# A change to a kernel

A Trainium2 kernel in raw Bass. Each change is traced through the code before it is run; then its result is given, and at the end why.

## The inputs

From the reference program:

~~~python
D_MODEL = 1024
BATCH = 1
SEQ = 1024
DEPTH = 1
N_ATTN_HEADS = 8
HEAD_DIM = 64
ATTN_WIDTH = N_ATTN_HEADS * HEAD_DIM
CONV_GROUPS = 8
CONV_WIDTH = 512
CONV_K = 3
D_FF = 4 * D_MODEL
PLE_DIM = 256
Q_BLOCK = 128
EPS = 1e-6
SPLIT_SIZES = (ATTN_WIDTH, ATTN_WIDTH, ATTN_WIDTH, CONV_WIDTH, CONV_WIDTH, CONV_WIDTH, D_MODEL, D_MODEL)
SPLIT_POINTS = tuple(int(v) for v in np.cumsum(SPLIT_SIZES)[:-1])
D_IN = sum(SPLIT_SIZES)
DEPTH_2 = 2
N_MEM = 256
BLOCK_Q = 128
MIX_WIDTH = D_MODEL
MEM_WIDTH = D_MODEL // 4
MAIN_WIDTH = MIX_WIDTH - MEM_WIDTH
MEM_HEADS = 4
MEM_DIM = MEM_WIDTH // MEM_HEADS
MLA_V = 64
MLA_HEADS = MAIN_WIDTH // MLA_V
MLA_NOPE = 64
MLA_ROPE = 32
MLA_QK = MLA_NOPE + MLA_ROPE
Q_LORA = 384
KV_LORA = 256
ROPE_THETA = 10000.0
MAX_POS_OFFSET = 4096
FOX_DIM = 64
FOX_HEADS = MAIN_WIDTH // FOX_DIM
N_A = (DEPTH_2 + 1) // 2
N_B = DEPTH_2 // 2
A_IN = Q_LORA + KV_LORA + MLA_ROPE + MEM_WIDTH + MIX_WIDTH
_drawn_inputs = setup_inputs
def setup_inputs(seed=0):
    out = dict(first_inputs(seed))
    for name, value in second_inputs(seed + 1).items():
        if name != "x":
            out[name + "_2"] = value
    return out
def setup_inputs(seed=0):
    import zlib
    import numpy as np
    out = dict(_drawn_inputs(seed))
    spreads = {}
    factors = {'g_ple': 8.0,
     'norm_pre_2': 5.145,
     'norm_post_2': 7.744,
     'mem_norm_2': 8.0,
     'q_norm_a_2': 8.0,
     'kv_norm_a_2': 8.0}
    for name, (base, spread) in spreads.items():
        noise = np.random.default_rng([zlib.crc32(name.encode()), seed]).standard_normal(out[name].shape)
        drawn = base * np.exp(spread * noise) if base else spread * noise
        out[name] = __import__('jax').numpy.asarray(drawn.astype(out[name].dtype))
    for name, factor in factors.items():
        out[name] = (out[name] * factor).astype(out[name].dtype)
    return out
~~~

## The kernel

This version passes the check below. Parts that the changes do not touch are left out, as marked.

~~~python
from contextlib import ExitStack
import numpy as np
import concourse.bass as bass
from concourse import mybir
F32 = mybir.dt.float32
F32R = mybir.dt.float32r
I32 = mybir.dt.int32
ALU = mybir.AluOpType
ACT = mybir.ActivationFunctionType
AX = mybir.AxisListType
P = 128
S = 1024
D = 1024
KT = D // P
HALF = 512
N_MEM = 256
# ... lines 17 to 29 left out
C_ID, C_ONE, C_TRI, C_REST = 0, 128, 256, 384
# ... lines 31 to 36 left out
V_PRE, V_POST, V_MLP, V_POSTMLP, V_PLE = 0, 8, 16, 24, 32
# ... lines 38 to 48 left out
class Tally:
# ... lines 50 to 53 left out
    def take(self, what, k=1):
        before = self.now(what)
        self.counts[what if isinstance(what, str) else id(what)] = before + k
        return before
    def next(self, what, k=1):
        return self.take(what, k) + k
def program(nc, wall, vecs, consts, xt, pt, memt, pos, spill_x, spill_o, spill_out, spill_gate, out):
    ctx = ExitStack()
    def sb(name, shape, dt):
        return ctx.enter_context(nc.sbuf_tensor(name, shape, dt))
    def sem(name):
        return ctx.enter_context(nc.semaphore(name))
# ... lines 66 to 71 left out
    zero_r = sb("zero_r", [P, P], F32R)
# ... lines 73 to 77 left out
    with nc.sbuf_tensor("xold_t", [P, KT, S], F32) as xold_t, nc.sbuf_tensor("z_t", [P, KT, S], F32) as z_t:
# ... lines 79 to 86 left out
    hh = sb("hh", [P, KT, S], F32R)
    hl = sb("hl", [P, KT, S], F32R)
# ... lines 89 to 92 left out
    def at(unit, name, shape, dt, extra=0):
        with ExitStack() as s:
            if unit or extra:
                s.enter_context(nc.sbuf_tensor(name + "_below", [P, unit * UNIT // 4 + extra // 4], F32))
            t = s.enter_context(nc.sbuf_tensor(name, shape, dt))
        return t
    assert region + UNITS * UNIT <= nc.sbuf_usable_end, (region, nc.sbuf_usable_end)
    gate_t = z_t
    ident, ones = con[:, C_ID:C_ID + P], con[:, C_ONE:C_ONE + P]
    x_t = at(0, "x_t", [P, KT, S], F32)
    y_t = at(8, "y_t", [P, KT, S], F32)
    sq = [at(24 + i, f"sq{i}", [P, S], F32) for i in range(2)]
    acc = at(26, "acc", [P, S], F32)
# ... lines 106 to 119 left out
    o_h, o_l = o_all[:, 0, :, :], o_all[:, 1, :, :]
    c_h, c_l = at(8, "c_h", [P, 4, S], F32R), at(12, "c_l", [P, 4, S], F32R)
    cc = at(16, "cc", [P, S], F32)
    cu = at(17, "cu", [P, 2 + S], F32)
    cv = at(19, "cv", [P, S], F32)
    mix_t = at(16, "mix_t", [P, KT, S], F32)
    ga, gc = at(24, "ga", [P, S], F32), at(25, "gc", [P, S], F32)
    f_h = [at(16 + 2 * i, f"f_h{i}", [P, 2, S], F32R) for i in range(2)]
    f_l = [at(20 + 2 * i, f"f_l{i}", [P, 2, S], F32R) for i in range(2)]
    row_sb = at(26, "row_sb", [P, S], F32)
# ... lines 130 to 140 stand in the diff
    vm_l = [at(19 + 2 * i, f"vm_l{i}", [P, 2, 2 * P], F32R, 2048) for i in range(2)]
    prob = [[at(16, "prob00", [P, S], F32), at(17, "prob01", [P, S], F32)],
            [at(22, "prob10", [P, S], F32), at(23, "prob11", [P, S], F32)]]
    pt_h = [at(24 + i, f"pt_h{i}", [P, HALF], F32R) for i in range(2)]
    pt_l = [at(24 + i, f"pt_l{i}", [P, HALF], F32R, 2048) for i in range(2)]
    ot = at(26, "ot", [P, S], F32)
    cq_t, ckv_t = at(3, "cq_t", [P, 3, S], F32), at(6, "ckv_t", [P, 2, S], F32)
    cq_h, cq_l = at(0, "cq_h", [P, 3, S], F32R), at(8, "cq_l", [P, 3, S], F32R)
    ckv_h, ckv_l = at(11, "ckv_h", [P, 2, S], F32R), at(13, "ckv_l", [P, 2, S], F32R)
# ... lines 150 to 174 left out
    ps = ctx.enter_context(nc.psum_tensor("ps", [P, 2, S], F32))
    aux = ctx.enter_context(nc.psum_tensor("aux", [P, 2, HALF], F32))
    row = aux[:, :, :].rearrange("p a b -> p (a b)")
    ob = ctx.enter_context(nc.psum_tensor("ob", [P, 2, HALF], F32))
    init_in, p_in, m_in, pos_in, xold_in = map(sem, ("init_in", "p_in", "m_in", "pos_in", "xold_in"))
    x_in = [sem(f"x_in{k}") for k in range(KT)]
    raw_in, out_in = [sem(f"raw_in{i}") for i in range(2)], [sem(f"out_in{i}") for i in range(4)]
    ot_out, spill_done, end_out = map(sem, ("ot_out", "spill_done", "end_out"))
    w_high, w_split, slab_begun, work_done = map(sem, ("w_high", "w_split", "slab_begun", "work_done"))
    work_free = [sem(f"work_free{i}") for i in range(2)]
    act_end, dve_end, act_chain, dve_chain = map(sem, ("act_end", "dve_end", "act_chain", "dve_chain"))
    const_ready = sem("const_ready")
    high_ready, tile_ready, tile_split = map(sem, ("high_ready", "tile_ready", "tile_split"))
    sq_ready, sq_used, rt_ready, rs_ready = map(sem, ("sq_ready", "sq_used", "rt_ready", "rs_ready"))
    msq_ready, macc_ready, mstat_done = map(sem, ("msq_ready", "macc_ready", "mstat_done"))
    nt_ready, nh_ready, norm_ready = map(sem, ("nt_ready", "nh_ready", "norm_ready"))
    upd_ready, final_ready = map(sem, ("upd_ready", "final_ready"))
    ln_ready, sp_ready, sph_ready, spl_ready = map(sem, ("ln_ready", "sp_ready", "sph_ready", "spl_ready"))
    tri_done, d_ready, pwh_ready, pwl_ready = map(sem, ("tri_done", "d_ready", "pwh_ready", "pwl_ready"))
    av_done, oh_ready, o_ready = map(sem, ("av_done", "oh_ready", "o_ready"))
    abs_ready, ea_ready, pw_ready, rest_done = map(sem, ("abs_ready", "ea_ready", "pw_ready", "rest_done"))
    z_done, z_free, piece_done, piece_free = map(sem, ("z_done", "z_free", "piece_done", "piece_free"))
    op_left, o_in = map(sem, ("op_left", "o_in"))
# ... lines 198 to 204 stand in the diff
    q_done, kv_done, vt_done = map(sem, ("q_done", "kv_done", "vt_done"))
    qh_ready, ql_ready, kvf_ready, kh_ready, kl_ready, vh_ready, vl_ready = \
        map(sem, ("qh_ready", "ql_ready", "kvf_ready", "kh_ready", "kl_ready", "vh_ready", "vl_ready"))
    fox_ready, fpiece_done, fpiece_free = map(sem, ("fox_ready", "fpiece_done", "fpiece_free"))
    fq_ready, fk_ready, fbias_ready, fqx_ready, fkx_ready, fvh_ready, fvl_ready = \
        map(sem, ("fq_ready", "fk_ready", "fbias_ready", "fqx_ready", "fkx_ready", "fvh_ready", "fvl_ready"))
    gate_out, gate_in = [sem(f"gate_out{i}") for i in range(2)], sem("gate_in")
    silu_ready = sem("silu_ready")
    block = ctx.enter_context(nc.Block())
    def barrier(eng, t, me):
        eng.drain().then_inc(me, 1)
        n = t.next("end")
# ... lines 217 to 282 left out
    def _(sp):
        sp.dma_start(con[:], consts).then_inc(init_in, 16)
        sp.dma_start(vec[:], vecs).then_inc(init_in, 16)
        for k in range(KT):
            sp.dma_start(x_t[:, k, :], xt[k * P:(k + 1) * P, :]).then_inc(x_in[k], 16)
# ... lines 288 to 296 left out
        for k in range(KT):
            sp.wait_ge(final_ready, k + 1)
            sp.dma_start(out[k * P:(k + 1) * P, :], x_t[:, k, :]).then_inc(end_out, 16)
        sp.wait_ge(end_out, 16 * KT)
    @block.gpsimd
    def _(pool):
        def split(s, slab_words):
            loaded, begun, high = slab_words
            pool.wait_ge(raw_in[s], loaded)
            if begun is not None:
                pool.wait_ge(slab_begun, begun)
            pool.tensor_tensor(wh[:, s, :, :], raw[:, s, :, :], ones.unsqueeze(1).broadcast_to([P, KT, P]), ALU.mult).then_inc(w_high, 1)
            pool.wait_ge(w_high, high)
            pool.tensor_tensor(wl[:, s, :, :], raw[:, s, :, :], wh[:, s, :, :].bitcast(F32), ALU.subtract).then_inc(w_split, 1)
# ... lines 311 to 319 left out
    def _(pe):
        t = Tally()
        def work():
            w = t.take("work")
            if w >= 2:
                pe.wait_ge(work_free[w % 2], w // 2)
            return w, w % 2
        def evacuated(w):
            pe.wait_ge(work_free[w % 2], w // 2 + 1)
# ... lines 329 to 333 left out
        def proj(w, sl, ks, rh, rl, n=S, ready=None):
            halves = [(a, min(a + HALF, n)) for a in range(0, n, HALF)]
            for i, k in enumerate(ks):
                if ready:
                    ready(i)
                for j, (lw, r) in enumerate(((wh, rh), (wh, rl), (wl, rh))):
                    for a, b in halves:
                        m = pe.matmul(ps[:, w, a:b], lw[:, sl, k, :], r[:, i, a:b],
                                      start=(i == 0 and j == 0), stop=(i == len(ks) - 1 and j == 2))
                        if t.fresh:
                            m.then_inc(slab_begun, 1)
                            t.fresh = False
            m.then_inc(work_done, 1)
        def product(ks, rh, rl, n=S, ready=None, sl=None):
            sl = slab() if sl is None else sl
# ... lines 349 to 355 stand in the diff
                ready(k)
                for i in range(2):
                    for j, (lw, r) in enumerate(((wh, rh), (wh, rl), (wl, rh))):
                        for a in (0, HALF):
                            m = pe.matmul(ps[:, slots[i], a:a + HALF], lw[:, slabs[i], k, :], r[:, k, a:a + HALF],
                                          start=(k == 0 and j == 0), stop=(k == KT - 1 and j == 2))
                            if j == a == 0 and k == (0, KT - 1)[i] and (i == 1 or not begun):
# ... lines 363 to 368 stand in the diff
                m = pe.transpose(ps[:, slot, j * P:(j + 1) * P], src[:, j * P:(j + 1) * P], ident)
                if j == 0 and slab_next:
                    m.then_inc(slab_begun, 1)
            m.then_inc(work_done, 1)
            return w
        def clear_sums(bank):
            pe.matmul(ob[:, bank, 0:8], zero_r[:, :].bitcast(F32), ones[:, 0:8], start=True, stop=True, skip_group_check=True)
        def column_sums(src, n, bank):
            for j in range(n // P):
                m = pe.matmul(ob[:, bank, j:j + 1], src[:, j * P:(j + 1) * P], ones[:, 0:1],
                              start=False, stop=True, skip_group_check=True)
            return m
        def square_sums(k, ktiles, n, bank=0):
            pe.wait_ge(sq_ready, t.next(sq_ready))
            if k == 0:
                clear_sums(bank)
            column_sums(sq[t.take("sq") % 2], n, bank).then_inc(sq_used, 1)
        def tile_sums(ktiles, n, bank=0):
            first = t.take("sq", ktiles)
            t.take(sq_ready, ktiles)
            clear_sums(bank)
            if ktiles > 2:
                pe.wait_ge(sq_used, first + ktiles - 1)
                column_sums(acc, n, bank)
# ... lines 393 to 398 stand in the diff
                m = pe.transpose(row[:, j * P:(j + 1) * P], rs[:, j:j + 1].broadcast_to([P, P]), ident)
                if j == 0 and slab_next:
                    m.then_inc(slab_begun, 1)
            m.then_inc(row_done, 1)
        def norm_stats(ktiles, n, slab_next=False):
            tile_sums(ktiles, n)
            norm_row(n, slab_next)
        def with_sums(make):
            for m in range(KT):
                make(m)
            tile_sums(KT, S)
        def norm_tiles(ktiles):
            base = t.take(norm_ready, ktiles)
            return lambda i: pe.wait_ge(norm_ready, base + i + 1)
        pe.wait_ge(init_in, 32)
        pe.wait_ge(const_ready, 1)
        norm_stats(KT, S)
        ready = norm_tiles(KT)
        def sb_project(piece, pair):
            if piece == "vt":
                evacuated(t.now("work") - 1)
                transposes(vts[pair % 2], 8)
            else:
                product(range(KT), hh, hl)
        def sb_part(step):
# ... lines 424 to 431 left out
            for k in range(a, b):
# ... lines 433 to 435 left out
                for j, (lw, r) in enumerate(((wh, hh), (wh, hl), (wl, hh))):
                    for c in range(0, S, HALF):
                        m = pe.matmul(ps[:, PIECE_SLOT, c:c + HALF], lw[:, t.sb_slab, k, :], r[:, k, c:c + HALF],
                                      start=(k == 0 and j == 0), stop=(k == KT - 1 and j == 2))
                        if t.fresh:
                            m.then_inc(slab_begun, 1)
# ... lines 442 to 484 left out
        two_products(hh, hl, ready, begun=False)
# ... lines 486 to 520 left out
        def from_split(ktiles):
            base = t.take(tile_split, ktiles)
            return lambda i: pe.wait_ge(tile_split, base + i + 1)
        ready = from_split(KT)
        with_sums(lambda m: product(range(KT), hh, hl, ready=ready if m == 0 else None))
        norm_row(S, slab_next=True)
        split_ready = norm_tiles(KT)
        def ready(k):
            square_sums(k, KT, S)
            split_ready(k)
        nch = FF // FF_CHUNK
        for c in range(nch + 1):
            if c == 0:
                two_products(hh, hl, ready)
                norm_row(S)
            elif c < nch:
                for j in range(2):
                    product(range(KT), hh, hl)
            if c > 0:
                b = t.take(tile_split, 2)
                for q in range(2):
                    sl = slab()
                    for m in range(4):
                        product([2 * m, 2 * m + 1], f_h[(c - 1) % 2], f_l[(c - 1) % 2], sl=sl,
                                ready=(lambda i: pe.wait_ge(tile_split, b + i + 1)) if q == m == 0 else None)
        ready = from_split(2)
        for m in range(KT):
            if m % 4 == 0:
                sl = slab()
            product([2 * (m % 4), 2 * (m % 4) + 1], p_h, p_l, sl=sl, ready=ready)
# ... lines 551 to 561 stand in the diff
        clear_sums(0)
        column_sums(m_acc, N_MEM, 0).then_inc(mstat_done, 1)
        tile_sums(KT, S, 1)
        norm_row(N_MEM)
        ready = norm_tiles(KT)
        row_made = False
        for layer in range(2):
            for j in range(2):
                product(range(KT), m_h, m_l, n=N_MEM, ready=ready)
                ready = None
                if not row_made:
                    norm_row(S)
                    row_made = True
            for j in range(2):
                w = product(range(KT), m_h, m_l, n=N_MEM)
                evacuated(w)
                transposes(mv, 2, slab_next=(layer == j == 1))
        ready = norm_tiles(KT)
        def attend(heads, pieces, project, q_of, k_of, v_of, rows, keys_of, causal, bias=None):
            def scores(n, qi):
# ... lines 582 to 588 left out
                if bias:
                    if qi == 0:
                        pe.wait_ge(ahead_ready, t.next(ahead_ready))
                    parts.append((bias[0][:, q0:q0 + P], bias[1], P))
                for a, b in widths(keys):
                    masked = causal and b == keys
                    for j, (l, r, n_rows) in enumerate(parts):
                        m = pe.matmul(ps[:, slot, a:b], l, r[0:n_rows, a:b], start=(j == 0),
                                      stop=(j == len(parts) - 1 and not masked), skip_group_check=True)
                    if masked:
                        m = pe.matmul(ps[:, slot, b - 256:b], id_r[:, :], neg_r[:, qi, :], start=False, stop=True,
                                      skip_group_check=True)
                m.then_inc(work_done, 1)
            def turn(n, j):
                if j == 0:
                    pe.wait_ge(pn_ready, t.next(pn_ready, 2))
# ... lines 605 to 656 left out
        def output(two):
            ready = from_split(KT)
            if two:
                pe.matmul(aux[:, 0, 0:8], zero_r[:, :].bitcast(F32), ones[:, 0:8], start=True, stop=True,
                          skip_group_check=True).then_inc(slab_begun, 1)
# ... lines 662 to 681 left out
        def latent_product(sl, ks, first, last, rh, rl, at_k):
            for k in ks:
                for j, (lw, r) in enumerate(((wh, rh), (wh, rl), (wl, rh))):
                    for a in (0, HALF):
                        m = pe.matmul(ps[:, 1, a:a + HALF], lw[:, sl, k, :], r[:, k - at_k, a:a + HALF],
                                      start=(k == first and j == 0), stop=(k == last and j == 2))
                        if t.fresh:
                            m.then_inc(slab_begun, 1)
# ... lines 690 to 713 left out
        def softmax(heads, max_operands, max_ready, parts, parts_ready, value_operands, value_ready, dgs):
            T, M, G = t.take("tiles", heads * N_HT), t.take("maxima", 8 * heads), t.take("sums", 2 * heads)
            def maximum(h, i):
# ... lines 717 to 722 left out
                for a, b in widths(keys):
                    pe.matmul(ps[:, 0, a:b], q[:, i * P:(i + 1) * P], k[:, a:b], start=True, stop=(b < keys),
                              skip_group_check=True)
                pe.matmul(ps[:, 0, keys - P:keys], id_r[:, :], neg_q, start=False, stop=True,
                          skip_group_check=True).then_inc(mx_done, 1)
            def scores(u):
# ... lines 729 to 741 left out
                if kb >= 4 * c:
                    m = pe.matmul(aux[:, u % 2, n0:n0 + P], neg_q, id_r[:, :], start=False, stop=True,
                                  skip_group_check=True)
                m.then_inc(st_done, 1)
            def values(u):
# ... lines 747 to 759 left out
                pe.matmul(ob[:, g % 2, n0:HALF], v_ones, pl, start=False, stop=last,
                          skip_group_check=True).then_inc(at_done, 1)
# ... lines 762 to 795 left out
        norm_stats(KT, S, slab_next=True)
        ready = norm_tiles(KT)
# ... lines 798 to 803 left out
        def fox_part(piece, a, b, pair):
# ... lines 805 to 810 left out
            for k in range(a, b):
# ... lines 812 to 814 left out
                for j, (lw, r) in enumerate(((wh, hh), (wh, hl), (wl, hh))):
                    for n0 in (0, HALF):
                        m = pe.matmul(ps[:, 1, n0:n0 + HALF], lw[:, state["fox"], k, :], r[:, k, n0:n0 + HALF],
                                      start=(k == 0 and j == 0), stop=(k == KT - 1 and j == 2))
                        if t.fresh:
                            m.then_inc(slab_begun, 1)
# ... lines 821 to 851 left out
    vcol = lambda c, rows=slice(0, P): vec[rows, c:c + 1]
# ... lines 853 to 855 left out
    def _(act):
        t = Tally()
        def work():
            w = t.take("work")
            act.wait_ge(work_done, w + 1)
            return w, w % 2
        def skip(n=1):
            t.take("work", n)
        def evacuated(w):
            act.wait_ge(work_free[w % 2], w // 2 + 1)
        def chain(ins):
            ins.then_inc(act_chain, 1)
            act.wait_ge(act_chain, t.next(act_chain))
        def copy(out_, in_, scale=1.0):
            return act.activation(out_, in_, ACT.Copy, scale=scale)
        def take_out(dst, func=ACT.Copy, n=S, **kw):
            w, slot = work()
            act.activation(dst, ps[:, slot, 0:n], func, **kw).then_inc(work_free[slot], 1)
            return w
        def square(src, n=S):
            i = t.take(sq_used)
            if i >= 2:
                act.wait_ge(sq_used, i - 1)
            act.activation(sq[i % 2][:, 0:n], src, ACT.Square).then_inc(sq_ready, 1)
        def roots(n, d, bank=0):
            act.wait_ge(sq_used, t.now(sq_used))
            act.activation(rt[bank][:, 0:n // P], ob[:, bank, 0:n // P], ACT.Sqrt, bias=ccol(C_EPS), scale=1.0 / d).then_inc(rt_ready, 1)
        def norm_stats(src, ktiles, n, d, ready=None):
            for k in range(ktiles):
                if ready:
                    ready(k)
                square(src[:, k, :], n)
            roots(n, d)
        def take_out_with_square(dst):
            w, slot = work()
            square(ps[:, slot, :])
            copy(dst, ps[:, slot, :]).then_inc(work_free[slot], 1)
        def norm_tiles(ktiles, n, dst, between=None):
            for k in range(ktiles):
                act.wait_ge(nt_ready, t.next(nt_ready))
                copy(dst[:, k, :], nt[k % 2][:, 0:n]).then_inc(nh_ready, 1)
                if between:
                    between(k)
# ... lines 899 to 906 left out
        norm_stats(x_t, KT, S, D, lambda k: act.wait_ge(x_in[k], 16))
# ... lines 908 to 923 left out
        for step in range(NU + 4):
# ... lines 925 to 939 left out
            if a < NU:
                act.wait_ge(abs_ready, a + 1)
                act.activation(e, e, ACT.Exp, scale=-1.0).then_inc(ea_ready, 1)
# ... lines 943 to 946 left out
            if a < NU:
                act.wait_ge(ea_ready, a + 1)
                act.activation(e, e, ACT.Ln, bias=ccol(C_ONE), scale=1.0).then_inc(ln_ready, 1)
# ... lines 950 to 955 left out
            if 0 <= done < NU and SB_UNITS[done][2] == 0:
# ... lines 957 to 962 left out
                copy(op_h[HI, cols], ob[0:64, 1, :]).then_inc(oh_ready, 1)
# ... lines 964 to 968 left out
            piece, _, tiles, pair, number = sb_piece(step)
# ... lines 970 to 982 left out
        for m in range(KT):
            if base + m > 0:
                act.wait_ge(tile_ready, base + m)
# ... lines 986 to 989 left out
        act.wait_ge(tile_ready, base + KT)
        act.dma_start(x_t[:, :, :], xt.rearrange("(k p) s -> p k s", p=P)).then_inc(xold_in, 16)
        for k in range(KT):
            copy(hh[:, k, :], mix_t[:, k, :]).then_inc(high_ready, 1)
        for m in range(KT):
            take_out_with_square(y_t[:, m, :])
        roots(S, D)
        updated_tile = updated()
        for k in range(KT):
            updated_tile(k)
            square(x_t[:, k, :])
            act.activation(hh[:, k, :], x_t[:, k, :], ACT.Identity, scale=vcol(V_MLP + k)).then_inc(nh_ready, 1)
        roots(S, D)
        nch = FF // FF_CHUNK
        for c in range(nch + 1):
            if c < nch:
                for j in range(2):
                    w = t.take("work")
                    evacuated(w)
                    chain(act.activation(ff[:, :], fr[:, :], ACT.Square))
                    copy(f_h[c % 2][:, j, :], ff[:, :]).then_inc(high_ready, 1)
            if c == 1:
                for m in range(KT):
                    take_out(y_t[:, m, :])
            elif 1 < c < nch:
                skip(KT)
            elif c == nch:
                act.wait_ge(work_done, t.now("work"))
                act.dma_start(p_t[:, :, :], pt.rearrange("(k p) s -> p k s", p=P)).then_inc(p_in, 16)
                for m in range(KT):
                    w = t.take("work")
                    evacuated(w)
                    square(y_t[:, m, :])
                    if m == 2:
# ... lines 1024 to 1046 stand in the diff
        def spill():
            act.dma_start(spill_x, x_t[:, :, :]).then_inc(spill_done, 16)
            spilled[0] += 16
        spill()
        act.wait_ge(mstat_done, 1)
        roots(N_MEM, D)
        roots(S, D, 1)
        barrier(act, t, act_end)
        norm_tiles(KT, N_MEM, m_h)
        def memory_out(i):
            layer, j = i // 4, i % 2
            if i % 4 < 2:
                w, slot = work()
                copy(km_h[layer][:, j, :], ps[:, slot, 0:N_MEM]).then_inc(high_ready, 1)
            else:
                take_out(mv[:, :], n=N_MEM)
                w, slot = work()
                copy(vm_h[layer][:, :, j * P:(j + 1) * P], ps[:, slot, 0:N_MEM].rearrange("p (k f) -> p k f", k=2)).then_inc(high_ready, 1)
        norm_tiles(KT, S, hh, memory_out)
        def attend(heads, pieces, project, keys_of, tile_of):
# ... lines 1067 to 1070 left out
            for now, before, piece, following in attention_steps(heads, pieces):
                groups = keys_of(before % 4) // 256 if before is not None else 0
                for i in range(2):
                    if i < groups:
                        turned()
                    if now is not None:
# ... lines 1077 to 1079 left out
                        act.wait_ge(nm_ready, t.next(nm_ready))
                        act.activation(prob[now % 2][i][:, 0:keys], ps[:, w % 2, 0:keys], ACT.Exp, bias=nm[:, j:j + 1],
                                       scale=1.0, accum_out=rsum[:, j:j + 1]).then_inc(work_free[w % 2], 1)
# ... lines 1083 to 1086 left out
                if before is not None:
# ... lines 1088 to 1094 left out
                    copy(ot[rows, c * 256:(c + 1) * 256], ob[0:64, o % 2, 0:256]).then_inc(oa_taken, 1)
# ... lines 1096 to 1110 left out
        def gate_to_dram(m, tiles=gt):
# ... lines 1112 to 1116 left out
            act.dma_start(spill_gate[m], tiles[i % 2][:, :]).then_inc(gate_out[i % 2], 16)
# ... lines 1118 to 1121 left out
        def gates_and_output(gates_here):
# ... lines 1123 to 1132 left out
            if gates_here:
                for m in range(KT):
                    if m > 0:
                        act.wait_ge(tile_ready, base + m)
# ... lines 1137 to 1141 left out
                act.wait_ge(tile_ready, base + KT)
# ... lines 1143 to 1145 left out
            else:
                residual()
                act.wait_ge(gate_in, 16)
                for m in range(KT + 1):
                    if m < KT:
                        act.activation(gate_t[:, m, :], gate_t[:, m, :], ACT.Silu).then_inc(silu_ready, 1)
                    if m > 0:
                        act.wait_ge(tile_ready, base + m)
# ... lines 1154 to 1208 left out
        def softmax(heads, lead, dgs, sums):
            T, M, G = t.take("tiles", heads * N_HT), t.take("maxima", 8 * heads), t.take("sums", 2 * heads)
            def diagonal(h, i):
# ... lines 1212 to 1215 left out
                act.activation(dgs[:, i // 4, i % 4 * P:(i % 4 + 1) * P], ident, ACT.Identity,
                               scale=nm[:, n % 4:n % 4 + 1]).then_inc(dg_ready, 1)
# ... lines 1218 to 1232 left out
            def log_sum(u):
# ... lines 1234 to 1237 left out
                act.activation(dst, ob[HI, g % 2, :], ACT.Ln).then_inc(ls_ready, 1)
            def inverse_sum(u):
                g, dst = of_chunk(u)
                act.wait_ge(ls_ready, G + g + 1)
                act.activation(dst, dst, ACT.Exp, scale=-1.0).then_inc(inv_ready, 1)
# ... lines 1243 to 1273 left out
        ready = updated()
# ... lines 1275 to 1280 left out
        w, slot = work()
        act.preload_act_table_set("natural_log_exp_and_others")
        act.activation(fx[:, :], ps[:, slot, :], ACT.Identity, bias=vcol(V_BF)).then_inc(work_free[slot], 1)
# ... lines 1284 to 1286 left out
        act.activation(fe[:, :], fe[:, :], ACT.Ln, bias=ccol(C_ONE), scale=1.0).then_inc(ln_ready, 1)
# ... lines 1288 to 1303 left out
        fox_base = t.now("tiles") - 2 * FOX_PAIRS * N_HT
# ... lines 1305 to 1334 left out
    def _(dve):
        t = Tally()
        def work():
            w = t.take("work")
            dve.wait_ge(work_done, w + 1)
            return w, w % 2
        def skip(n=1):
            t.take("work", n)
        def evacuated(w):
            dve.wait_ge(work_free[w % 2], w // 2 + 1)
        def link(ins):
            ins.then_inc(dve_chain, 1)
            return t.next(dve_chain)
        def chain(ins):
            dve.wait_ge(dve_chain, link(ins))
        def low(dst, src, hi):
            return dve.tensor_tensor(dst, src, hi.bitcast(F32), ALU.subtract)
        def low_out(dst, hi, slot_src, slot):
            dve.wait_ge(high_ready, t.next(high_ready))
            low(dst, slot_src, hi).then_inc(work_free[slot], 1)
        def norm_row(n, bank=0):
# ... lines 1356 to 1362 stand in the diff
                    if first > 0:
# ... lines 1364 to 1370 stand in the diff
            return add
        def add_squares(ktiles):
            add = square_adder(ktiles)
            for k in range(1, ktiles - 1):
                add(k)
        def norm_tiles(src, ktiles, n, gain, hi, lo, between=None):
            base = t.take(norm_ready, ktiles)
            for k in range(ktiles + 1):
                if k < ktiles:
                    if k >= 2:
                        dve.wait_ge(norm_ready, base + k - 1)
                    dve.scalar_tensor_tensor(out=nt[k % 2][:, 0:n], in0=src[:, k, :], scalar=vcol(gain + k),
                                                 in1=row[:, 0:n], op0=ALU.mult, op1=ALU.mult).then_inc(nt_ready, 1)
                if k > 0:
                    dve.wait_ge(nh_ready, t.next(nh_ready))
                    low(lo[:, k - 1, :], nt[(k - 1) % 2][:, 0:n], hi[:, k - 1, :]).then_inc(norm_ready, 1)
                    if between:
                        between(k - 1)
        def norm(src, ktiles, n, gain, hi, lo, bank=0):
            norm_row(n, bank)
            norm_tiles(src, ktiles, n, gain, hi, lo)
        def update(ysrc, xsrc, dst, gain, ready=upd_ready, low_part=None, squares=None):
            norm_row(S)
            before = None
            for k in range(KT + 1):
                if k < KT:
                    now = link(dve.scalar_tensor_tensor(out=ysrc[:, k, :], in0=ysrc[:, k, :], scalar=vcol(gain + k),
                                                        in1=row[:, :], op0=ALU.mult, op1=ALU.mult))
                if k > 0:
                    dve.wait_ge(dve_chain, before)
                    dve.tensor_tensor(dst[:, k - 1, :], xsrc[:, k - 1, :], ysrc[:, k - 1, :], ALU.add).then_inc(ready, 1)
                    if low_part and k > 1:
                        low_part(k - 2)
                    if squares and k > 1:
                        squares(k - 2)
                before = now
# ... lines 1407 to 1411 left out
        def q_pair(q_high, q_low):
            w, slot = work()
            dve.wait_ge(high_ready, t.next(high_ready))
# ... lines 1415 to 1417 left out
            i.then_inc(work_free[slot], 1)
# ... lines 1419 to 1427 left out
        def sb_take(piece, pair, slot, free):
            if piece == "v":
                return
            dve.wait_ge(high_ready, t.next(high_ready))
# ... lines 1432 to 1445 left out
        for step in range(NU + 4):
# ... lines 1447 to 1485 left out
            if 0 <= done < NU and SB_UNITS[done][2] == 0:
                chunk = SB_UNITS[done][1]
                dve.wait_ge(oh_ready, t.next(oh_ready))
                cols = slice(chunk * HALF, (chunk + 1) * HALF)
                low(op_l[LO, cols], ob[0:64, 0, :], op_h[LO, cols])
                low(op_l[HI, cols], ob[0:64, 1, :], op_h[HI, cols]).then_inc(o_ready, 1)
            piece, _, tiles, pair, number = sb_piece(step)
# ... lines 1493 to 1496 left out
        for j in range(CONV_TILES):
# ... lines 1498 to 1500 left out
            dve.tensor_tensor(cu[:, 2:2 + S], ps[:, slot, :], cc[:, :], ALU.mult).then_inc(work_free[slot], 1)
# ... lines 1502 to 1509 left out
            dve.tensor_tensor(cv[:, :], cv[:, :], ps[:, slot, :], ALU.mult).then_inc(work_free[slot], 1)
            dve.wait_ge(high_ready, t.next(high_ready))
            low(c_l[:, j, :], cv[:, :], c_h[:, j, :]).then_inc(tile_split, 1)
        for m in range(KT):
# ... lines 1514 to 1516 left out
            dve.tensor_tensor(ga[:, :], ps[:, slot, :], ga[:, :], ALU.mult).then_inc(work_free[slot], 1)
            w2, slot = work()
            evacuated(wc)
            dve.tensor_tensor(gc[:, :], ps[:, slot, :], gc[:, :], ALU.mult).then_inc(work_free[slot], 1)
            evacuated(w)
            evacuated(w2)
            dve.tensor_tensor(mix_t[:, m, :], ga[:, :], gc[:, :], ALU.add).then_inc(tile_ready, 1)
        for k in range(KT):
            dve.wait_ge(high_ready, t.next(high_ready))
            low(hl[:, k, :], mix_t[:, k, :], hh[:, k, :]).then_inc(tile_split, 1)
# ... lines 1527 to 1529 left out
        def low_part(k):
            dve.wait_ge(nh_ready, t.next(nh_ready))
            dve.scalar_tensor_tensor(out=hl[:, k, :], in0=x_t[:, k, :], scalar=vcol(V_MLP + k),
                                     in1=hh[:, k, :].bitcast(F32), op0=ALU.mult, op1=ALU.subtract).then_inc(norm_ready, 1)
        t.take(norm_ready, KT)
        t.take("sq", KT)
        update(y_t, x_t, x_t, V_POST, low_part=low_part)
        low_part(KT - 1)
        norm_row(S)
        chain(dve.tensor_copy(row_sb[:, :], row[:, :]))
        nch = FF // FF_CHUNK
        t.take(tile_split, CONV_TILES + KT)
        def up_low(c, j):
            dve.wait_ge(high_ready, t.next(high_ready))
            low(f_l[c % 2][:, j, :], ff[:, :], f_h[c % 2][:, j, :]).then_inc(tile_split, 1)
            t.take(tile_split)
        for c in range(nch + 1):
            if c < nch:
                for j in range(2):
                    w, slot = work()
                    dve.scalar_tensor_tensor(out=fr[:, :], in0=ps[:, slot, :], scalar=0.0, in1=row_sb[:, :],
                                             op0=ALU.max, op1=ALU.mult).then_inc(work_free[slot], 1)
                    if j == 0:
                        up_low(c, 0)
            if c == 1:
                skip(KT)
            elif c > 1:
                if c == nch:
                    squares = square_adder(KT)
                for m in range(KT):
                    w, slot = work()
                    dve.tensor_tensor(y_t[:, m, :], y_t[:, m, :], ps[:, slot, :], ALU.add).then_inc(work_free[slot], 1)
                    if c == nch and m > 1:
                        squares(m - 1)
                    if c == nch and m == 4:
                        for k in range(2):
                            dve.wait_ge(high_ready, t.next(high_ready))
# ... lines 1567 to 1584 stand in the diff
        norm(m_t, KT, N_MEM, V_MEM, m_h, m_l)
        def memory_out(i):
            layer, j = i // 4, i % 2
            if i % 4 < 2:
                w, slot = work()
                low_out(km_l[layer][:, j, :], km_h[layer][:, j, :], ps[:, slot, 0:N_MEM], slot)
            else:
                skip()
                w, slot = work()
                low_out(vm_l[layer][:, :, j * P:(j + 1) * P], vm_h[layer][:, :, j * P:(j + 1) * P],
                        ps[:, slot, 0:N_MEM].rearrange("p (k f) -> p k f", k=2), slot)
        norm_row(S, 1)
        norm_tiles(x_t, KT, S, V_PRE2, hh, hl, memory_out)
        def attend(heads, pieces, project, keys_of):
# ... lines 1599 to 1603 left out
            def normed(n, qi, w):
                i = (2 * n + qi) % 4
                evacuated(w)
                chain(dve.reciprocal(rinv[:, i:i + 1], rsum[:, i:i + 1]))
                p = prob[n % 2][qi][:, 0:keys_of(n % 4)]
                dve.tensor_scalar(p, p, rinv[:, i:i + 1], None, ALU.mult).then_inc(pn_ready, 1)
            def turned():
                g = t.take("pt")
                dve.wait_ge(pth_ready, t.next(pth_ready))
# ... lines 1613 to 1634 left out
        def gates_and_output(gain, ready, gates_here):
            barrier(dve, t, dve_end)
            n_out = t.take("out_use", KT) // 4
            for m in range(KT):
# ... lines 1639 to 1646 left out
                dve.tensor_tensor(g, g, go[m % 4][:, :], ALU.mult).then_inc(tile_ready, 1)
                dve.wait_ge(high_ready, t.next(high_ready))
# ... lines 1649 to 1652 left out
            squares = square_adder(KT) if ready is upd_ready else None
# ... lines 1654 to 1682 left out
        w, slot = work()
        norm(cq_t, 3, S, V_QN, cq_h, cq_l)
        dve.wait_ge(sin_ready, t.next(sin_ready))
        chain(dve.tensor_scalar(trig[96:P, :], trig[96:P, :], ccol(C_SIGN, slice(96, P)), None, ALU.mult))
        rope(slot, qf).then_inc(work_free[slot], 1)
# ... lines 1688 to 1693 left out
        dve.wait_ge(high_ready, t.next(high_ready))
# ... lines 1695 to 1700 left out
        def latent_rope(h):
            dve.wait_ge(q_done, h + 1)
            dve.tensor_tensor(qf[HI, :], ps[HI, 1, :], trig[HI, :], ALU.mult).then_inc(rope_ready, 1)
# ... lines 1704 to 1714 left out
        def softmax(heads, lead, sums, sent):
            T, M, G = t.take("tiles", heads * N_HT), t.take("maxima", 8 * heads), t.take("sums", 2 * heads)
# ... lines 1717 to 1722 left out
            def low_part(u):
# ... lines 1724 to 1734 left out
            def weighted(step):
# ... lines 1736 to 1744 left out
                dve.tensor_tensor(ot[rows, c * HALF:(c + 1) * HALF], ob[0:64, g % 2, :], sums[g % 2][rows, :],
                                  ALU.mult).then_inc(ot_made, 1)
# ... lines 1747 to 1766 left out
        chain(dve.scalar_tensor_tensor(out=fe[:, :], in0=fx[:, :], scalar=0.0, in1=fe[:, :], op0=ALU.min, op1=ALU.subtract))
        chain(dve.tensor_tensor_scan(out=fx[:, :], data0=fone[:, :], data1=fe[:, :], initial=0.0, op0=ALU.mult, op1=ALU.add))
# ... lines 1769 to 1772 left out
        chain(dve.scalar_tensor_tensor(out=fq_base[:, :], in0=fe[:, :], scalar=ccol(C_QL), in1=fq_base[:, :],
                                       op0=ALU.mult, op1=ALU.add))
        chain(dve.tensor_scalar(fx[:, :], fsum_f, ccol(C_KH), ccol(C_KONE), ALU.mult, ALU.add))
        for kb, rows in ((fkb[0], HI), (fkb[1], LO)):
            dve.scalar_tensor_tensor(out=kb[rows, :], in0=fe[rows, :], scalar=ccol(C_KL, rows), in1=fx[rows, :],
                                     op0=ALU.mult, op1=ALU.add).then_inc(dve_chain, 1)
        dve.wait_ge(dve_chain, t.next(dve_chain, 2))
# ... lines 1780 to 1782 left out
        fox_base = t.now("tiles") - 2 * FOX_PAIRS * N_HT
# ... lines 1784 to 1817 left out
    for at, a, b in cols:
        full[:, at:at + b - a] = w[:, a:b]
    return full
def weight_stream(w_in, w_attn_out, w_conv_out, w_o, w_up, w_down, w_ple_gate, w_ple_proj, w_mem_kv,
# ... lines 1822 to 1839 left out
    pp = tiles_of(w_ple_proj)
# ... lines 1841 to 1863 left out
    for at, g in gains:
# ... lines 1865 to 1873 left out
    before = i[:, None] < i[None, :]
# ... lines 1875 to 1924 left out
~~~

## The check

Each version is built for the chip and then run in the instruction-level simulator with its race detector on. The run must end, and the outputs must be finite and agree with the reference within bounds. A version can fail by a data race, a semaphore race, a deadlock, NaN or inf, wrong values, a read of memory that it has not written, or a refusal by the build. The simulator fills memory that was never written with NaN and refuses most reads of bytes that still belong to an earlier tile.

## Change 1, to the kernel above

~~~diff
--- before.py
+++ after.py
@@ -130,11 +130,13 @@
     fr, ff = at(24, "fr", [P, S], F32), at(25, "ff", [P, S], F32)
     p_t = at(16, "p_t", [P, 2, S], F32)
     p_h, p_l = at(20, "p_h", [P, 2, S], F32R), at(16, "p_l", [P, 2, S], F32R)
-    pg = at(22, "pg", [P, S], F32)
+    pp = [at(u, f"pp{u}", [P, S], F32)[:, :] for u in (18, 19, 22, 23)] + [y_t[:, k, :] for k in range(4)]
+    pg = [at(u, f"pg{u}", [P, S], F32) for u in (20, 12)]
+    ple_row = at(21, "ple_row", [P, S], F32)
     m_t = at(16, "m_t", [P, KT, N_MEM], F32)
     m_h, m_l = at(10, "m_h", [P, KT, N_MEM], F32R), at(12, "m_l", [P, KT, N_MEM], F32R)
     mv = at(14, "mv", [P, N_MEM], F32)
-    m_sq, m_acc = at(18, "m_sq", [P, KT, N_MEM], F32), at(20, "m_acc", [P, N_MEM], F32)
+    m_sq, m_acc = at(14, "m_sq", [P, KT, N_MEM], F32), at(13, "m_acc", [P, N_MEM], F32)
     km_h = [at(18 + 2 * i, f"km_h{i}", [P, 2, N_MEM], F32R) for i in range(2)]
     km_l = [at(18 + 2 * i, f"km_l{i}", [P, 2, N_MEM], F32R, 2048) for i in range(2)]
     vm_h = [at(19 + 2 * i, f"vm_h{i}", [P, 2, 2 * P], F32R) for i in range(2)]
@@ -198,7 +200,7 @@
     nm_ready, pn_ready, pt_done = map(sem, ("nm_ready", "pn_ready", "pt_done"))
     pth_ready, ptl_ready, oa_done, oa_taken = map(sem, ("pth_ready", "ptl_ready", "oa_done", "oa_taken"))
     table_ready, sin_ready, qn_ready, rope_ready = map(sem, ("table_ready", "sin_ready", "qn_ready", "rope_ready"))
-    row_done = sem("row_done")
+    row_done, ple_ready = map(sem, ("row_done", "ple_ready"))
     mx_done, mx_free, dg_ready = map(sem, ("mx_done", "mx_free", "dg_ready"))
     st_done, ex_ready, ph_ready, pl_ready, at_done = map(sem, ("st_done", "ex_ready", "ph_ready", "pl_ready", "at_done"))
     ls_ready, inv_ready, ot_made = map(sem, ("ls_ready", "inv_ready", "ot_made"))
@@ -349,7 +351,7 @@
             w, slot = work()
             proj(slot, sl, ks, rh, rl, n, ready)
             return w
-        def two_products(rh, rl, ready, begun=True):
+        def two_products(rh, rl, ready, begun=True, between=None):
             slabs, slots = [slab(), slab()], [work()[1], work()[1]]
             t.fresh = False
             for k in range(KT):
@@ -363,6 +365,8 @@
                                 m.then_inc(slab_begun, 1)
                     if k == KT - 1:
                         m.then_inc(work_done, 1)
+                        if between and i == 0:
+                            between()
         def transposes(src, n, slab_next=False):
             w, slot = work()
             for j in range(n):
@@ -393,6 +397,24 @@
             for i in range(first + max(ktiles - 1, 0) if ktiles > 2 else first, first + ktiles):
                 pe.wait_ge(sq_ready, i + 1)
                 column_sums(sq[i % 2], n, bank).then_inc(sq_used, 1)
+        def sums_so_far(ktiles, late, bank=0):
+            t.sq_first = t.take("sq", ktiles)
+            t.take(sq_ready, ktiles)
+            clear_sums(bank)
+            pe.wait_ge(sq_used, t.sq_first + ktiles - late)
+            column_sums(acc, S, bank)
+        def late_sum(k, bank=0):
+            pe.wait_ge(sq_ready, t.sq_first + k + 1)
+            column_sums(sq[(t.sq_first + k) % 2], S, bank).then_inc(sq_used, 1)
+        def with_late_sums(wait_tile, bank=0):
+            def ready(k):
+                if k == KT - 2:
+                    sums_so_far(KT, 2, bank)
+                elif k == KT - 1:
+                    late_sum(KT - 2, bank)
+                    late_sum(KT - 1, bank)
+                wait_tile(k)
+            return ready
         def norm_row(n, slab_next=False):
             pe.wait_ge(rs_ready, t.next(rs_ready))
             for j in range(n // P):
@@ -551,11 +573,10 @@
             ready = None
             if m == 0:
                 tile_sums(KT, S)
-            elif m == 1:
-                norm_row(S)
-        norm_stats(KT, S, slab_next=True)
-        nready = norm_tiles(KT)
-        two_products(hh, hl, nready)
+                ready = lambda i: norm_row(S) if i else None
+        pe.matmul(ob[:, 1, 0:8], zero_r[:, :].bitcast(F32), ones[:, 0:8], start=True, stop=True,
+                  skip_group_check=True).then_inc(slab_begun, 1)
+        two_products(hh, hl, with_late_sums(norm_tiles(KT)), between=lambda: norm_row(S))
         for _ in range(KT - 2):
             product(range(KT), hh, hl)
         pe.wait_ge(macc_ready, 1)
@@ -1024,23 +1045,27 @@
                         act.wait_ge(p_in, 16)
                         for k in range(2):
                             copy(p_h[:, k, :], p_t[:, k, :]).then_inc(high_ready, 1)
+        take_out(pp[0])
         roots(S, D)
         updated_tile = updated()
-        for k in range(KT):
+        for k, projected in enumerate(((1, 2), (3, 4), (5,), (6,), (7,), (), (), ())):
+            for m in projected:
+                take_out(pp[m])
             updated_tile(k)
             square(x_t[:, k, :])
-            take_out(y_t[:, k, :])
+            act.activation(hh[:, k, :], x_t[:, k, :], ACT.Identity, scale=vcol(V_PLE + k)).then_inc(nh_ready, 1)
         roots(S, D)
-        norm_tiles(KT, S, hh)
         act.dma_start(m_t[:, :, :], memt.rearrange("(k p) s -> p k s", p=P)).then_inc(m_in, 16)
         act.wait_ge(m_in, 16)
         act.activation(m_sq[:, :, :], m_t[:, :, :], ACT.Square).then_inc(msq_ready, 1)
         base = t.take(tile_ready, KT)
         for m in range(KT):
+            w = t.take("work")
+            evacuated(w)
+            act.activation(pg[m % 2][:, :], pg[m % 2][:, :], ACT.Sigmoid).then_inc(ple_ready, 1)
             if m > 0:
                 act.wait_ge(tile_ready, base + m)
                 square(x_t[:, m - 1, :])
-            take_out(pg[:, :], ACT.Sigmoid)
         act.wait_ge(tile_ready, base + KT)
         square(x_t[:, KT - 1, :])
         spilled = [0]
@@ -1356,7 +1381,7 @@
             dve.wait_ge(rt_ready, t.next(rt_ready))
             dve.reciprocal(rs[:, 0:n // P], rt[bank][:, 0:n // P]).then_inc(rs_ready, 1)
             dve.wait_ge(row_done, t.next(row_done))
-        def square_adder(ktiles):
+        def square_adder(ktiles, late=1):
             first = t.take("sq", ktiles)
             def add(k):
                 if k == 1:
@@ -1364,7 +1389,7 @@
                         dve.wait_ge(sq_used, first)
                     dve.wait_ge(sq_ready, first + 2)
                     dve.tensor_tensor(acc[:, :], sq[first % 2][:, :], sq[(first + 1) % 2][:, :], ALU.add).then_inc(sq_used, 2)
-                elif 1 < k < ktiles - 1:
+                elif 1 < k < ktiles - late:
                     dve.wait_ge(sq_ready, first + k + 1)
                     dve.wait_ge(sq_used, first + k)
                     dve.tensor_tensor(acc[:, :], acc[:, :], sq[(first + k) % 2][:, :], ALU.add).then_inc(sq_used, 1)
@@ -1567,18 +1592,35 @@
                             low(p_l[:, k, :], p_t[:, k, :], p_h[:, k, :]).then_inc(tile_split, 1)
             if c < nch:
                 up_low(c, 1)
+        def ple_low(k):
+            dve.wait_ge(nh_ready, t.next(nh_ready))
+            dve.scalar_tensor_tensor(out=hl[:, k, :], in0=x_t[:, k, :], scalar=vcol(V_PLE + k),
+                                     in1=hh[:, k, :].bitcast(F32), op0=ALU.mult, op1=ALU.subtract).then_inc(norm_ready, 1)
+        t.take(norm_ready, KT)
+        update(y_t, x_t, x_t, V_POSTMLP, low_part=ple_low, squares=square_adder(KT, 2))
+        ple_low(KT - 1)
+        skip(KT)
+        norm_row(S)
+        chain(dve.tensor_copy(ple_row[:, :], row[:, :]))
+        def ple_scaled(m):
+            w, slot = work()
+            if m >= 2:
+                dve.wait_ge(tile_ready, tiles + m - 1)
+            dve.tensor_tensor(pg[m % 2][:, :], ps[:, slot, :], ple_row[:, :], ALU.mult).then_inc(work_free[slot], 1)
+        def ple_added(m):
+            dve.wait_ge(ple_ready, m + 1)
+            chain(dve.tensor_tensor(pg[m % 2][:, :], pg[m % 2][:, :], pp[m], ALU.mult))
+            dve.tensor_tensor(x_t[:, m, :], x_t[:, m, :], pg[m % 2][:, :], ALU.add).then_inc(tile_ready, 1)
+        tiles = KT
         squares = square_adder(KT)
-        update(y_t, x_t, x_t, V_POSTMLP, squares=squares)
-        skip(KT)
-        norm(x_t, KT, S, V_PLE, hh, hl)
+        ple_scaled(0)
+        ple_scaled(1)
         dve.wait_ge(msq_ready, 1)
         dve.tensor_reduce(m_acc[:, :], m_sq[:, :, :].rearrange("p k s -> p s k"), AX.X, ALU.add).then_inc(macc_ready, 1)
-        squares = square_adder(KT)
         for m in range(KT):
-            w = t.take("work")
-            evacuated(w)
-            chain(dve.tensor_tensor(pg[:, :], pg[:, :], y_t[:, m, :], ALU.mult))
-            dve.tensor_tensor(x_t[:, m, :], x_t[:, m, :], pg[:, :], ALU.add).then_inc(tile_ready, 1)
+            if m > 1:
+                ple_scaled(m)
+            ple_added(m)
             if m > 1:
                 squares(m - 1)
         barrier(dve, t, dve_end)
~~~

### Trace

1. Inventory of the hunks.
 - Buffers: `pp` takes units 18, 19, 22, 23 and `y_t` tiles 0..3 (units 8..11). `pg` becomes two tiles (units 20 and 12). `ple_row` is unit 21, `m_sq` moves to 14-15, `m_acc` to 13.
 - Semaphore `ple_ready` is added.
 - PE: `two_products` gets `between`; `sums_so_far`, `late_sum` and `with_late_sums` are new. The first row is made inside projection 1. A dummy matmul into `ob` bank 1 increments `slab_begun`.
 - ACT: projections go to `pp`, unnormalised `hh` is written with gain V_PLE, and the sigmoid runs in place on `pg`.
 - DVE: `square_adder` gets `late`. `ple_low`, `ple_row`, `ple_scaled` and `ple_added` replace the norm and the old loop.

2. Is the arithmetic equal? Before, the gate operand was x·gain·row. Now `hh` + `hl` is x·gain, and `ps * ple_row` applies the row afterwards. The row depends only on the token column, so it factors out of the contraction. The sigmoid sees the same argument, then multiplies by `pp[m]` and is added to x. Equal.

3. Bytes of `pp`. Units 18-19 and 22-23 held `f_h[1]` and `f_l[1]`. The first write, `take_out(pp[0])`, waits for `work_done` of projection 0, which PE finishes after every down product; matmuls complete in program order per the Trainium skill's TensorE page. For `y_t`: pp[4] is written at k=1 after `updated_tile(0)`, pp[5] at k=2 after tile 1, pp[6] at k=3 after tile 2, pp[7] at k=4 after tile 3. The add that signals `upd_ready` is the last read of each `y_t` tile. Closed.

4. Bytes of `pg` and `ple_row`. Units 20-21 are `p_h`, read last by projection 7. DVE writes `ple_row` after the second `row_done`, which PE reaches later, and `pg[0]` after that. `pg[1]` is `y_t` tile 4, already consumed in the update; the second row depends on the squares of all updated tiles. Closed.

5. Memory buffers. `m_t` lands on units 16-17, where `p_l` was: ACT has waited for `work_done` of projection 7 by k=4. `m_sq` on `y_t` tiles 6-7 follows `updated_tile(7)`. `m_acc` on unit 13 is read by PE before `mstat_done`, which ACT awaits before the barrier, so `m_l` at 12-13, written by DVE after the barrier, is ordered. `m_h` at 10-11 overwrites pp[6], pp[7], whose readers were DVE's own earlier multiplies, signalled onwards by `tile_ready`. `mv` at 14 overwrites `m_sq` after the reduce. `km_*` and `vm_*` on 18-21 also follow the barrier.

6. Can the first row deadlock? PE finishes projection 0, does `tile_sums`, starts projection 1, and at i=1 calls `norm_row`, waiting on `rs_ready`. ACT does `take_out(pp[0])`, needing only projection 0, then `roots`. DVE reciprocates and waits for `row_done`. PE then finishes projection 1. ACT asks for pp[1] only after `roots`. The lambda returns None at i=0, so `row_done` rises once. The row goes to `aux`, not to the open `ps` group. No cycle.

7. Slots. Projection m needs m-2 taken out. ACT order is pp[0]; 1,2; 3,4; 5; 6; 7. pp[4] at k=1 needs pp[2], taken at k=0. pp[7] at k=4 needs pp[5], taken at k=2. The gates' slots need pp[6] and pp[7]; neither they nor the update wait on gate results before then. Closed.

8. Square counts, with F the base. DVE's `late=2` adder: add(1) gives F+2, adds 2..5 give F+6. ACT's square(6) needs F+5 and square(7) needs F+6, both without PE. PE at k=6 waits `sq_first + 8 - 2` = F+6, then sums `acc`. At k=7 it waits `sq_ready` F+7 and F+8 and adds both remaining squares, giving F+8. ACT `roots` waits for F+8. No other increment can satisfy F+6, since PE's own come after. `clear_sums(0)` follows the first `rs_ready`, so the earlier ACT read of `ob` bank 0 is over.

9. Does the update interleave? At DVE k=3: add of tile 2, `ple_low(1)`, squares(1). ACT square(2) needs F+1, given by squares(1), which needs only squares 0 and 1. At k=4, `ple_low(2)` waits for the third `nh_ready`, behind square(2). At k=8: `ple_low(6)`, then squares(6), which does nothing; `ple_low(7)` follows. `norm_ready` rises by 8, matching PE's take, and DVE's `t.take(norm_ready, KT)` keeps its base aligned. `nt_ready` loses its eight on both sides.

10. Second row. `between` runs after gate 0's `work_done` at k=7, i=0. It waits on DVE's `rs_ready`, which needs ACT `roots`, which needs the late sums just issued. Gate 1's remaining matmuls follow. DVE reads gate 0 only after `row_done`. The `ps`, `ob` and `aux` banks involved are separate. The old row's last reader, the k=7 scaling, precedes the new `rs_ready`.

11. Does the dummy matmul release a slab early? It follows projection 7 in PE order, so its completion means the last projection slab has been read. It replaces the increment from `norm_stats(..., slab_next=True)`, one for one, and stands before the two `slab()` calls, which may need the next split. The second gate slab's increment is unchanged. `ob` bank 1 has no pending reader in the printed lines, and `clear_sums(1)` resets it later. Its operands match `clear_sums`.

12. Gate loop. ACT's `evacuated(w)` waits for the DVE product into `pg[m%2]`, then the sigmoid raises `ple_ready` to m+1. `ple_added(m)` waits for m+1, chains the multiply, adds and raises `tile_ready`. `ple_scaled(2)` waits `tile_ready` KT+1, i.e. tile 0 added; `ple_scaled(7)` waits KT+6, i.e. tile 5. Is `tiles = KT` right? Printed earlier increments are the eight of `mix_t`; other DVE lines there are left out. A larger count would weaken the wait behind DVE's own earlier reads.

13. Deadlock in that loop? DVE m=2: scaled(2), added(2) needs `ple_ready` 3. ACT at m=1 squares x tile 0 once tile 0 is added, then does sigmoid 2. ACT's square(2) at m=3 needs two uses, from squares(1) at DVE m=2, which waits for square(1), done at ACT m=2 after sigmoid 2. At m=7 squares(6) ends the adds, and PE's `tile_sums` takes the last. No cycle. `msq_ready` needs nothing from the loop.

14. Legality: each DVE product has one PSUM input, and Pool is not involved. Space does not grow, since every unit lies inside the existing region.

15. No fault was found. The riskiest access is `pp[4..7]` over live `y_t` tiles, closed by `updated_tile(k)` preceding the next trip's `take_out(pp[m])`; next is the slab release by the dummy matmul. The forecast is a pass, with remaining doubt in the omitted `slab` and `updated` lines.

Verdict before the run: it passes the check (chance of passing: 88 in 100).

### Result

The version passed the check. It also gave the right result on a Trainium2 chip.

## Why change 1 passed

A near version read memory that it had not written, or went out of bounds:

~~~text
RuntimeError: Attempt to read data for sbuf tensor z_t (id: 18) accessed memory that's potentially conflicting with
  - hl (line 63, 
~~~

From that version to this one:

~~~diff
--- before.py
+++ after.py
@@ -131,10 +131,11 @@
     p_t = at(16, "p_t", [P, 2, S], F32)
     p_h, p_l = at(20, "p_h", [P, 2, S], F32R), at(16, "p_l", [P, 2, S], F32R)
-    pg = [at(22 + i, f"pg{i}", [P, S], F32) for i in range(2)]
+    pp = [at(u, f"pp{u}", [P, S], F32)[:, :] for u in (18, 19, 22, 23)] + [y_t[:, k, :] for k in range(4)]
+    pg = [at(u, f"pg{u}", [P, S], F32) for u in (20, 12)]
     ple_row = at(21, "ple_row", [P, S], F32)
     m_t = at(16, "m_t", [P, KT, N_MEM], F32)
     m_h, m_l = at(10, "m_h", [P, KT, N_MEM], F32R), at(12, "m_l", [P, KT, N_MEM], F32R)
     mv = at(14, "mv", [P, N_MEM], F32)
-    m_sq, m_acc = at(18, "m_sq", [P, KT, N_MEM], F32), at(20, "m_acc", [P, N_MEM], F32)
+    m_sq, m_acc = at(14, "m_sq", [P, KT, N_MEM], F32), at(13, "m_acc", [P, N_MEM], F32)
     km_h = [at(18 + 2 * i, f"km_h{i}", [P, 2, N_MEM], F32R) for i in range(2)]
     km_l = [at(18 + 2 * i, f"km_l{i}", [P, 2, N_MEM], F32R, 2048) for i in range(2)]
@@ -1045,10 +1046,10 @@
                         for k in range(2):
                             copy(p_h[:, k, :], p_t[:, k, :]).then_inc(high_ready, 1)
-        take_out(z_t[:, 0, :])
+        take_out(pp[0])
         roots(S, D)
         updated_tile = updated()
-        for k, projected in enumerate(((1, 2), (3, 4), (5,), (6, 7), (), (), (), ())):
+        for k, projected in enumerate(((1, 2), (3, 4), (5,), (6,), (7,), (), (), ())):
             for m in projected:
-                take_out(z_t[:, m, :])
+                take_out(pp[m])
             updated_tile(k)
             square(x_t[:, k, :])
@@ -1609,5 +1610,5 @@
         def ple_added(m):
             dve.wait_ge(ple_ready, m + 1)
-            chain(dve.tensor_tensor(pg[m % 2][:, :], pg[m % 2][:, :], z_t[:, m, :], ALU.mult))
+            chain(dve.tensor_tensor(pg[m % 2][:, :], pg[m % 2][:, :], pp[m], ALU.mult))
             dve.tensor_tensor(x_t[:, m, :], x_t[:, m, :], pg[m % 2][:, :], ALU.add).then_inc(tile_ready, 1)
         tiles = KT
~~~

The place most easily broken is storage for the eight `w_ple_proj` results. They must stay alive from `take_out` until `ple_added`. In between, `ple_low(k)` writes every `hl[:, k, :]` for the gate products.

The near version kept the results in `z_t`. Its `with nc.sbuf_tensor(...)` scope ends before `hl` is allocated, and the message says a read of `z_t` conflicts with `hl`. The message is cut off, so the exact read is likely, not certain, to be the `z_t[:, m, :]` operand in `ple_added`. By then `ple_low` had replaced those bytes.

The deciding rule comes from the check and the message: most reads of bytes that now belong to another tile are refused.

The passing version uses `pp`: units 18, 19, 22, 23 and `y_t[:, k, :]` for k 0 to 3, all in the region that `at` lays out, apart from `hl`. Units 18, 19, 22, 23 held `f_h[1]` and `f_l[1]`, which PE finished reading before projection 0. `pp[4]` to `pp[7]` are written only after `updated_tile(0)` to `updated_tile(3)`, which is why the tuple became `(6,), (7,)`: with `(6, 7)` at k=3, `pp[7]` could overwrite y tile 3 before its update, since nothing would order the two. `m_sq` and `m_acc` moved to 14 and 13, off `pp[0]`, `pp[1]` and `pg[0]`.

The trace in hindsight. The forecast was right. Step 3 decided most of it, matching each `y_t` reuse to its `updated_tile`; steps 4 and 5 placed the other tiles. No step compared `pp` with `hl`, the overlap that broke the near version; step 14 only says the units lie inside the region.

Step 13 is false in "needs two uses": `act.wait_ge(sq_used, i - 1)` with i = F+2, F being the base of this second set of squares, asks for F+1, one use, although `squares(1)` supplies two. Step 9 is incomplete in "needs only squares 0 and 1": the adder also waits `sq_used` to reach `first` when `first > 0`, but ACT's `roots` awaited that count before square 0, so the conclusion holds. Step 14 is too broad in "each DVE product has one PSUM input": the multiply in `ple_added` reads `pg` and `pp[m]`, both in SBUF, so the bound is at most one.

Step 12's `tiles = KT` and step 15's `slab` and `updated` rested on left-out lines; the pass settles those doubts for this check.

To carry over. When a change keeps results alive across a phase that now writes other tiles earlier, list every tile sharing the chosen bytes, including those allocated after a closed `with` scope, and compare their first writes with the last read of the kept results.
